# A change to a kernel

A Trainium2 kernel in raw Bass. Each change is traced through the code before it is run; then its result is given, and at the end why.

## The reference

~~~python
import jax, jax.numpy as jnp
from jax import lax
import numpy as np
D_MODEL = 1024
BATCH = 1
SEQ = 2048
DEPTH = 1
CTX_LEN = 256
GRID_W = 64
EXPAND = 2
MIX_WIDTH = EXPAND * D_MODEL
HGRN_WIDTH = MIX_WIDTH // 2
FOURIER_WIDTH = MIX_WIDTH - HGRN_WIDTH
HGRN_HEAD_DIM = 128
HGRN_HEADS = HGRN_WIDTH // HGRN_HEAD_DIM
FOURIER_GROUPS = 4
FOURIER_GROUP_DIM = FOURIER_WIDTH // FOURIER_GROUPS
IN_WIDTH = 5 * HGRN_WIDTH + 2 * FOURIER_WIDTH
CHUNK = 32
POS_BASE = 10000.0
EPS = 1e-6
F_MIN = 1e-6
kernel_name = "hybrid_hgrn2_fnet_prefix"
F32 = jnp.float32
def rmsnorm(x, w):
    xf = x.astype(F32)
    y = xf * lax.rsqrt(jnp.mean(xf * xf, axis=-1, keepdims=True) + EPS)
    return (y * w.astype(F32)).astype(x.dtype)
def sincos_2d(length, dim):
    rows = length // GRID_W
    row = jnp.repeat(jnp.arange(rows, dtype=F32), GRID_W)
    col = jnp.tile(jnp.arange(GRID_W, dtype=F32), rows)
    quarter = dim // 4
    omega = jnp.power(POS_BASE, -jnp.arange(quarter, dtype=F32) / quarter)
    def axis_code(p):
        ang = p[:, None] * omega[None, :]
        return jnp.concatenate([jnp.sin(ang), jnp.cos(ang)], axis=-1)
    return jnp.concatenate([axis_code(row), axis_code(col)], axis=-1)
def to_heads(t):
    return t.reshape(t.shape[:-1] + (HGRN_HEADS, HGRN_HEAD_DIM))
def split_proj(p):
    a = HGRN_WIDTH
    return jnp.split(p, [a, 2 * a, 3 * a, 4 * a, 5 * a, 5 * a + FOURIER_WIDTH], axis=-1)
def layer_lower_bounds(lower_bounds):
    p = jax.nn.softmax(lower_bounds.astype(F32), axis=1)
    return jnp.cumsum(p, axis=1) - p[:, :1]
def forget_gate(z, lb):
    z = z.astype(F32)
    lb = lb.reshape(HGRN_HEADS, HGRN_HEAD_DIM)
    k = (1.0 - lb) * jax.nn.sigmoid(-z)
    log_f = jnp.log(jnp.maximum(1.0 - k, F_MIN))
    return k, log_f
def chunk_scan(q, k, v, log_f, s0):
    b_, length, h, _ = q.shape
    dv = v.shape[-1]
    n = length // CHUNK
    def blocks(t):
        return t.reshape(b_, n, CHUNK, h, t.shape[-1]).transpose(1, 0, 3, 2, 4)
    tri = jnp.tril(jnp.ones((CHUNK, CHUNK), dtype=bool))[:, :, None]
    def step(state, inp):
        qc, kc, vc, gc = inp
        bcum = jnp.cumsum(gc, axis=2)
        o_inter = jnp.einsum("bhtd,bhde->bhte", qc * jnp.exp(bcum), state)
        rel = jnp.where(tri, bcum[:, :, :, None, :] - bcum[:, :, None, :, :], 0.0)
        decay = jnp.where(tri, jnp.exp(rel), 0.0)
        scores = jnp.einsum("bhtd,bhsd,bhtsd->bhts", qc, kc, decay)
        o_intra = jnp.einsum("bhts,bhse->bhte", scores, vc)
        b_end = bcum[:, :, -1:, :]
        state = state * jnp.exp(b_end)[:, :, 0, :, None] + jnp.einsum(
            "bhsd,bhse->bhde", kc * jnp.exp(b_end - bcum), vc)
        return state, o_inter + o_intra
    s_final, o = lax.scan(step, s0, (blocks(q), blocks(k), blocks(v), blocks(log_f)))
    return o.transpose(1, 0, 3, 2, 4).reshape(b_, length, h, dv), s_final
def final_state(k, v, log_f):
    bcum = jnp.cumsum(log_f, axis=1)
    w = k * jnp.exp(bcum[:, -1:] - bcum)
    return jnp.einsum("bthd,bthe->bhde", w, v)
def fourier_mix(u, w_four, b_four):
    b_, length, _ = u.shape
    ug = u.astype(F32).reshape(b_, length, FOURIER_GROUPS, FOURIER_GROUP_DIM)
    spec = jnp.fft.fftn(ug, axes=(1, 3), norm="ortho").real
    y = jnp.einsum("blgc,gcd->blgd", spec, w_four.astype(F32)).reshape(b_, length, FOURIER_WIDTH)
    return (y + b_four.astype(F32)).astype(u.dtype)
def mix_stream(h, w_in, lb_f, lb_b, s0_f, s0_b, hn_w, w_four, b_four, w_out):
    p = h @ w_in
    i_in, z_f, z_b, q_in, gate_a, u_f, gate_f = split_proj(p)
    v = to_heads(i_in).astype(F32)
    q = jax.nn.silu(to_heads(q_in).astype(F32))
    k_f, g_f = forget_gate(to_heads(z_f), lb_f)
    k_b, g_b = forget_gate(to_heads(z_b), lb_b)
    o_f, s_f = chunk_scan(q, k_f, v, g_f, s0_f)
    flip = lambda t: jnp.flip(t, axis=1)
    o_b, s_b = chunk_scan(flip(q), flip(k_b), flip(v), flip(g_b), s0_b)
    o = o_f + flip(o_b)
    o = o * lax.rsqrt(jnp.mean(o * o, axis=-1, keepdims=True) + EPS)
    o = o * hn_w.astype(F32).reshape(HGRN_HEADS, HGRN_HEAD_DIM)
    y_a = o.reshape(h.shape[:-1] + (HGRN_WIDTH,)).astype(h.dtype) * jax.nn.silu(gate_a)
    y_f = fourier_mix(u_f, w_four, b_four) * jax.nn.silu(gate_f)
    out = jnp.concatenate([y_a, y_f], axis=-1) @ w_out
    return out, s_f, s_b
def context_final_states(h, w_in, lb_f, lb_b):
    p = h @ w_in[:, :3 * HGRN_WIDTH]
    i_in, z_f, z_b = jnp.split(p, [HGRN_WIDTH, 2 * HGRN_WIDTH], axis=-1)
    v = to_heads(i_in).astype(F32)
    k_f, g_f = forget_gate(to_heads(z_f), lb_f)
    k_b, g_b = forget_gate(to_heads(z_b), lb_b)
    flip = lambda t: jnp.flip(t, axis=1)
    return final_state(k_f, v, g_f), final_state(flip(k_b), flip(v), flip(g_b))
def setup_inputs(seed: int = 0) -> dict:
    key = jax.random.key(seed)
    ks = jax.random.split(key, 14)
    d = D_MODEL
    nrm = lambda k, s: jax.random.normal(k, s, dtype=F32)
    return {
        "x": nrm(ks[0], (BATCH, SEQ, d)),
        "c": nrm(ks[1], (BATCH, d)),
        "ctx": nrm(ks[2], (BATCH, CTX_LEN, d)),
        "c_ctx": nrm(ks[3], (d,)),
        "norm_w": 1.0 + 0.02 * nrm(ks[4], (DEPTH, d)),
        "w_ada": 0.5 * d ** -0.5 * nrm(ks[5], (DEPTH, d, 3 * d)),
        "b_ada": 0.01 * nrm(ks[6], (DEPTH, 3 * d)),
        "w_in": d ** -0.5 * nrm(ks[7], (DEPTH, d, IN_WIDTH)),
        "lower_bounds": 1.0 + 0.1 * nrm(ks[8], (2, DEPTH, HGRN_WIDTH)),
        "hgrn_norm_w": 1.0 + 0.02 * nrm(ks[9], (DEPTH, HGRN_WIDTH)),
        "w_fourier": FOURIER_GROUP_DIM ** -0.5 * nrm(ks[10], (DEPTH, FOURIER_GROUPS, FOURIER_GROUP_DIM, FOURIER_GROUP_DIM)),
        "b_fourier": 0.01 * nrm(ks[11], (DEPTH, FOURIER_WIDTH)),
        "w_out": MIX_WIDTH ** -0.5 * nrm(ks[12], (DEPTH, MIX_WIDTH, d)),
        "final_norm_w": 1.0 + 0.02 * nrm(ks[13], (d,)),
    }
def reference(x, c, ctx, c_ctx, norm_w, w_ada, b_ada, w_in, lower_bounds, hgrn_norm_w,
              w_fourier, b_fourier, w_out, final_norm_w):
    b_, length, d = x.shape
    x = x + sincos_2d(length, d).astype(x.dtype)[None]
    lbs = layer_lower_bounds(lower_bounds)
    sc = jax.nn.silu(c)
    scc = jax.nn.silu(c_ctx)
    zero = jnp.zeros((b_, HGRN_HEADS, HGRN_HEAD_DIM, HGRN_HEAD_DIM), dtype=F32)
    for l in range(DEPTH):
        shift, scale, gate = jnp.split(sc @ w_ada[l] + b_ada[l], 3, axis=-1)
        shift_c, scale_c, gate_c = jnp.split(scc @ w_ada[l] + b_ada[l], 3, axis=-1)
        hc = rmsnorm(ctx, norm_w[l]) * (1.0 + scale_c) + shift_c
        if l < DEPTH - 1:
            out_c, s_f, s_b = mix_stream(hc, w_in[l], lbs[0, l], lbs[1, l], zero, zero,
                                         hgrn_norm_w[l], w_fourier[l], b_fourier[l], w_out[l])
        else:
            s_f, s_b = context_final_states(hc, w_in[l], lbs[0, l], lbs[1, l])
        hx = rmsnorm(x, norm_w[l]) * (1.0 + scale[:, None]) + shift[:, None]
        out_x, _, _ = mix_stream(hx, w_in[l], lbs[0, l], lbs[1, l], s_f, s_b,
                                 hgrn_norm_w[l], w_fourier[l], b_fourier[l], w_out[l])
        x = x + gate[:, None] * out_x
        if l < DEPTH - 1:
            ctx = ctx + gate_c * out_c
    return rmsnorm(x, final_norm_w)
_drawn_inputs = setup_inputs
def setup_inputs(seed=0):
    import zlib
    import numpy as np
    out = dict(_drawn_inputs(seed))
    spreads = {}
    factors = {'ctx': 51.148,
     'c_ctx': 64.0,
     'norm_w': 8.0,
     'b_ada': 8.0,
     'hgrn_norm_w': 27.864,
     'b_fourier': 51.017,
     'final_norm_w': 7.815}
    for name, (base, spread) in spreads.items():
        noise = np.random.default_rng([zlib.crc32(name.encode()), seed]).standard_normal(out[name].shape)
        drawn = base * np.exp(spread * noise) if base else spread * noise
        out[name] = __import__('jax').numpy.asarray(drawn.astype(out[name].dtype))
    for name, factor in factors.items():
        out[name] = (out[name] * factor).astype(out[name].dtype)
    return out
~~~

## The kernel

This version passes the check below. Parts that the changes do not touch are left out, as marked.

~~~python
from contextlib import ExitStack
import concourse.bass as bass
import numpy as np
from concourse import mybir
from concourse.alu_op_type import AluOpType as ALU
F32 = mybir.dt.float32
F32R = mybir.dt.float32r
U8 = mybir.dt.uint8
ACT = mybir.ActivationFunctionType
AX = mybir.AxisListType
P = 128
D = 1024
SEQ = 2048
CTX = 256
GRID_W = 64
KT = D // P
HEADS = 8
HG = HEADS * P
FG = 4
FC = 256
# ... lines 21 to 23 left out
GRP = 512
NG = SEQ // GRP
TPG = GRP // P
# ... lines 27 to 34 left out
def after(n):
    return n + 1
def row_on_all(ap_1d, n):
    return ap_1d.rearrange("(o n) -> o n", o=1).to_broadcast([P, n])
class Room:
# ... lines 40 to 51 left out
    def sb(self, name, shape, dt=F32):
        return self.stack.enter_context(self.nc.sbuf_tensor(f"{self.stage}_{name}", shape, dt))
    def ps(self, name, shape=(P, GRP), dt=F32):
# ... lines 55 to 67 left out
def constants(nc, masks_in, ident, masks):
    with Room(nc, "const") as r:
        wide = r.sb("wide", [P, 2, MASKED, P])
        cleared, ident_done, masks_here, masks_done = (r.sem(n) for n in ("cleared", "ident_done", "masks_here", "masks_done"))
# ... lines 72 to 85 left out
def modulation(nc, conds, w_ada, b_ada, b_ada_cols, norm_w_cols, bounds_cols, ident, mod_mul, mod_add, one_minus_lb, gate_row):
    AB = 3 * D // GRP
    GB = 2 * D // GRP
    with Room(nc, "mod") as r:
# ... lines 90 to 97 left out
        gate = r.sb("gate", [1, D])
# ... lines 99 to 168 left out
def hidden(nc, stage, src, tiles, stream, row_code, col_code, mod_mul, mod_add, ident, h_hi, h_lo):
# ... lines 170 to 174 left out
    with Room(nc, stage) as r:
# ... lines 176 to 183 left out
        ps = [[r.ps(f"ps{b}{i}", [P, KT // 2, P]) for i in range(2)] for b in range(2)]
# ... lines 185 to 204 left out
        with nc.Block() as block:
# ... lines 206 to 224 left out
            def _(v):
# ... lines 226 to 236 left out
                def split(i, b):
                    t = i * RING + b
                    at = bass.ds(t * P, P)
                    v.wait_ge(modulated, after(t + 1))
                    nc.vector.tensor_copy(h_hi[:, :, at], h[b % 2][:]).then_inc(split_hi, 1)
                    v.wait_ge(split_hi, after(t + 1))
                    nc.vector.tensor_tensor(h_lo[:, :, at], h[b % 2][:], h_hi[:, :, at].bitcast(F32), ALU.subtract).then_inc(split_done, 1)
# ... lines 244 to 293 left out
def context(nc, w_in, one_minus_lb, ident, h_hi, h_lo, states):
    CT = CTX // P
    TURNS = HEADS // 2
    with Room(nc, "ctx") as r:
        def two(name, shape, dt=F32):
# ... lines 299 to 306 left out
        key, gate, suffix = two_by_direction("key", [P, CTX]), two_by_direction("gate", [P, CTX]), two_by_direction("suffix", [P, CTX])
# ... lines 308 to 323 left out
        with nc.Block() as block:
# ... lines 325 to 335 left out
            def _(act):
# ... lines 337 to 340 left out
                def leave_banks(i, s):
                    h = 2 * i + s
                    for d in range(2):
                        act.wait_ge(z_done, after(2 * h + d + 1))
                        nc.scalar.activation(key[s][d][:], ps_z[d][:], ACT.Sigmoid, scale=-1.0).then_inc(sig_done, 1)
# ... lines 346 to 375 left out
            def _(pe):
# ... lines 377 to 392 left out
                def finish(i, s):
                    h = 2 * i + s
                    for d in range(2):
                        pe.wait_ge(weighed, after(2 * h + d + 1))
                        pe.wait_ge(turned_copied, after(2 * h))
                        for t in range(CT):
                            last = nc.tensor.transpose(ps_kt[d][:, t, :], key[s][d][:, t * P:(t + 1) * P], ident[:])
# ... lines 400 to 418 left out
            def _(v):
                def split_low(i, s):
                    for n, j in enumerate(PARTS[s]):
                        v.wait_ge(hi_done, after(5 * i + 3 * s + n + 1))
                        nc.vector.tensor_tensor(lo[s][j][:], raw[s][j][:], hi[s][j][:].bitcast(F32), ALU.subtract).then_inc(lo_done[s], 1)
                def weigh(i, s):
                    h = 2 * i + s
                    for d in range(2):
                        v.wait_ge(sig_done, after(2 * h + d + 1))
                        nc.vector.tensor_scalar(key[s][d][:], key[s][d][:], one_minus_lb[:, d, bass.ds(h, 1)], None,
                                                ALU.mult).then_inc(key_done, 1)
                    for d in range(2):
                        v.wait_ge(key_done, after(2 * h + d + 1))
                        nc.vector.tensor_scalar(gate[s][d][:], key[s][d][:], -1.0, 1.0, ALU.mult, ALU.add).then_inc(gate_raw, 1)
                    for d in range(2):
                        v.wait_ge(gate_raw, after(4 * h + d + 1))
                        nc.vector.tensor_scalar(gate[s][d][:], gate[s][d][:], F_MIN, None, ALU.max).then_inc(gate_raw, 1)
                    for d in range(2):
                        v.wait_ge(gate_raw, after(4 * h + 3 + d))
                        if d == 0:
                            out, data = suffix[s][0][:, CTX - 2::-1], gate[s][0][:, CTX - 1:0:-1]
                        else:
                            out, data = suffix[s][1][:, 1:CTX], gate[s][1][:, 0:CTX - 1]
                        nc.vector.tensor_tensor_scan(out, data, ones[:, 0:CTX - 1], 1.0, ALU.mult, ALU.mult).then_inc(scan_done, 1)
                    for d in range(2):
                        v.wait_ge(scan_done, after(2 * h + d + 1))
                        nc.vector.tensor_tensor(key[s][d][:], key[s][d][:], suffix[s][d][:], ALU.mult).then_inc(weighed, 1)
# ... lines 446 to 462 left out
def natural(nc, w_in, h_hi, h_lo, value_rows, gate_rows_a):
    W = 256
    STORE = 4
    TURNS = HG // W
    FILLS = NT // 2
    with Room(nc, "nat") as r:
# ... lines 469 to 472 left out
        ps = [[r.ps(f"ps{b}{i}", [P, 2, W]) for i in range(4)] for b in range(2)]
        w_here, hi_done, lo_done, product, evacuated = ([r.sem(f"{n}{b}") for b in range(2)] for n in
                                                        ("w_here", "hi_done", "lo_done", "product", "evacuated"))
# ... lines 476 to 480 left out
        with nc.Block() as block:
# ... lines 482 to 488 left out
            def _(v):
                with v.Fori(0, TURNS) as i:
                    for b in range(2):
                        v.wait_ge(w_here[b], after((i + 1) * DMA))
                        v.wait_ge(product[b], after(i * FILLS))
# ... lines 494 to 497 left out
            def _(pe):
                with pe.Fori(0, TURNS) as i:
                    for b in range(2):
                        pe.wait_ge(lo_done[b], after(i + 1))
                        for fill in range(FILLS):
                            pe.wait_ge(evacuated[b], after(i * FILLS + max(fill - 3, 0)))
                            for u in range(2):
                                t = 2 * fill + u
                                for k in range(KT):
                                    last = mm3(nc, ps[b][fill % 4][:, u, :], h_hi[:, k, t * P:(t + 1) * P],
                                               h_lo[:, k, t * P:(t + 1) * P], hi[b][:, k, :], lo[b][:, k, :], k == 0, k == KT - 1)
                            last.then_inc(product[b], 1)
            @block.scalar
            def _(act):
                with act.Fori(0, TURNS) as i:
                    for b in range(2):
                        for fill in range(FILLS):
                            o, first = fill // 2 % 2, 2 * fill % STORE
                            act.wait_ge(product[b], after(i * FILLS + fill + 1))
                            if first == 0:
                                act.wait_ge(stored[o], after((i * 4 + 2 * b + fill // 4) * DMA))
                            nc.scalar.activation(out[o][:, first:first + 2, :], ps[b][fill % 4][:],
                                                 funcs[b]).then_inc(evacuated[b], 1)
                            if first:
                                act.wait_ge(evacuated[b], after(i * FILLS + fill + 1))
                                t = 2 * fill - first
# ... lines 524 to 526 left out
PIECES = {
    "query": (COL_Q, ACT.Silu, 1.0),
# ... lines 529 to 533 left out
OF_NEXT = ("query", "key_f", "key_b")
OF_THIS = ("gate_f", "wave")
def first_head(nc, w_in, h_hi, h_lo, scratch):
    with Room(nc, "first") as r:
# ... lines 538 to 542 left out
        ps = [r.ps(f"ps{i}") for i in range(4)]
        w_here = [r.sem(f"w_here{j}") for j in range(n)]
        hi_done, lo_done, product, evacuated = (r.sem(s) for s in ("hi_done", "lo_done", "product", "evacuated"))
        stored = [r.sem(f"stored{j}") for j in range(n)]
        w_view = w_in[0].rearrange("(k p) n -> p k n", p=P)
        with nc.Block() as block:
            @block.sync
            def _(sp):
                for j, name in enumerate(OF_NEXT):
# ... lines 552 to 561 left out
            def _(pe):
                for j in range(n):
                    pe.wait_ge(lo_done, j + 1)
                    for g in range(NG):
                        if j:
                            pe.wait_ge(evacuated, (j - 1) * NG + g + 1)
                        for k in range(KT):
                            last = mm3(nc, ps[g][:], hi[j][:, k, :], lo[j][:, k, :], h_hi[:, k, g * GRP:(g + 1) * GRP],
                                       h_lo[:, k, g * GRP:(g + 1) * GRP], k == 0, k == KT - 1)
                        last.then_inc(product, 1)
            @block.scalar
            def _(act):
                for j, name in enumerate(OF_NEXT):
                    if j >= 2:
                        act.wait_ge(stored[j - 2], DMA)
                    for g in range(NG):
                        act.wait_ge(product, j * NG + g + 1)
                        nc.scalar.activation(out[j % 2][:, g * GRP:(g + 1) * GRP], ps[g][:], PIECES[name][1],
                                             scale=PIECES[name][2]).then_inc(evacuated, 1)
                    act.wait_ge(evacuated, (j + 1) * NG)
# ... lines 582 to 603 stand in the diff
    with Room(nc, "head") as r:
        raw = r.sb("raw", [P, KT, P])
        hi = [r.sb(f"hi{b}", [P, KT, P], F32R) for b in range(2)]
        lo = [r.sb(f"lo{b}", [P, KT, P], F32R) for b in range(2)]
        projected = [r.sb(f"projected{b}", [P, GRP]) for b in range(2)]
# ... lines 609 to 617 stand in the diff
        o = [r.sb(f"o{d}", [P, TPG, P]) for d in range(2)]
        ps_proj = [r.ps(f"ps_proj{b}") for b in range(2)]
        ps = [[r.ps(f"ps{d}{i}", [P, TPG, P]) for i in range(3)] for d in range(2)]
        w_here = r.sem("w_here", from_zero=True)
        hi_done, lo_done = r.sem("hi_done"), r.sem("lo_done")
# ... lines 623 to 625 left out
        cleared = r.sem("cleared")
        product = [r.sem(f"product{d}") for d in range(2)]
        operand = [r.sem(f"operand{d}") for d in range(2)]
        gated = [r.sem(f"gated{d}") for d in range(2)]
        totalled = [r.sem(f"totalled{d}") for d in range(2)]
        copied = [r.sem(f"copied{d}") for d in range(2)]
# ... lines 632 to 634 left out
        o_copied = [r.sem(f"o_copied{d}") for d in range(2)]
# ... lines 636 to 639 left out
        def meeting(ap, d, size):
            lead = "p t" if len(ap.shape) == 3 else "p"
            both = ap.rearrange(f"{lead} (n two b) -> {lead} n two b", two=2, b=size)
            return both[:, :, :, 1 - d, :] if len(ap.shape) == 3 else both[:, :, 1 - d, :]
        def group_of(d, g):
            return g if d == 0 else NG - 1 - g
        def in_time(ap, d):
# ... lines 647 to 656 stand in the diff
        def halves_at(g, slot, last):
            n = g * PER_STEP + slot
            return n if n < 2 * NG * len(pieces(0, last)) else None
        def next_step(h, g):
            return (h, g + 1) if g < NG - 1 else (h + 1, 0)
        r.start_at_one()
        with nc.Block() as block:
            @block.gpsimd
            def _(pool):
                for d in range(2):
                    pool.memset(score[d][:], 0.0).then_inc(cleared, 1)
                def turn(h, last):
                    for j, (name, head) in enumerate(pieces(h, last)):
                        pool.wait_ge(lo_done, after(5 * h + j))
                        pool.dma_start(raw[:], w_view[:, :, bass.ds(PIECES[name][0] + head * P, P)]).then_inc(w_here, DMA)
                with pool.Fori(0, HEADS - 1) as h:
                    turn(h, False)
                turn(HEADS - 1, True)
            @block.sync
            def _(sp):
                def start_state(h):
                    for d in range(2):
                        sp.wait_ge(chained[d], after(CHAIN * NG * h))
                        sp.dma_start(state[d][:, TPG, :], states[d][bass.ds(h * P, P), :]).then_inc(start_here[d], DMA)
                def load(h, g):
                    for d in range(2):
                        t = group_of(d, g) * GRP
                        sem, b = loaded[d][g % 2], g % 2
                        sp.dma_start(query[d][b][:], scratch["query"][bass.ds(h * P, P), t:t + GRP]).then_inc(sem, DMA)
                        sp.dma_start(key[d][b][:], scratch[key_names[d]][bass.ds(h * P, P), t:t + GRP]).then_inc(sem, DMA)
                        sp.dma_start(value[d][b][:], value_rows[t:t + GRP, bass.ds(h * P, P)].rearrange("(t p) n -> p t n", p=P)
                                     ).then_inc(sem, DMA)
                def turn(h, last):
                    start_state(h)
                    for g in range(NG):
                        if g == NG - 1 and last:
                            break
                        for d in range(2):
                            sp.wait_ge(product[d], after(PROD * (NG * h + g)))
# ... lines 696 to 706 left out
            def _(pe):
                def project_half(h, last, g, slot):
                    n = halves_at(g, slot, last)
                    if n is None:
                        return
                    unit, half = n // 2, n % 2
                    j, group = unit // NG, unit % NG
                    b = PIECE_SLOT[j]
                    if group == 0 and half == 0:
                        pe.wait_ge(lo_done, after(5 * h + j + 1))
                    if half == 0:
                        if unit < 2:
                            pe.wait_ge(proj_copied, after(20 * h))
                        else:
                            pe.wait_ge(proj_copied, after(20 * h + unit - 1))
                    for k in range(half * KT // 2, (half + 1) * KT // 2):
                        done = mm3(nc, ps_proj[unit % 2][:], hi[b][:, k, :], lo[b][:, k, :],
                                   h_hi[:, k, group * GRP:(group + 1) * GRP], h_lo[:, k, group * GRP:(group + 1) * GRP],
                                   k == 0, k == KT - 1)
                    if half == 1:
                        done.then_inc(proj_done, 1)
                def tile(ap, t):
                    return ap[:, t * P:(t + 1) * P]
                def step(h, g, last):
                    n, b = NG * h + g, g % 2
                    project_half(h, last, g, 0)
                    for d in range(2):
# ... lines 734 to 759 stand in the diff
                                    s, q = slice(s * size, (s + 1) * size), slice(q * size, (q + 1) * size)
# ... lines 761 to 777 stand in the diff
                    project_half(h, last, g, 9)
                    for d in range(2):
                        pe.wait_ge(copied[d], after(MASKED * n + MASKED))
                        pe.wait_ge(chained[d], after(CHAIN * n + TPG))
                        for t in range(TPG):
                            before = t if d == 0 else TPG - 1 - t
                            nc.tensor.matmul(ps[d][2][:, t, :], score[d][:, t, :], value[d][b][:, t, :], start=True, stop=False)
                            done = nc.tensor.matmul(ps[d][2][:, t, :], tile(query[d][b], t), state[d][:, before, :], start=False, stop=True)
                        done.then_inc(product[d], 1)
                pe.wait_ge(cleared, 5)
                with pe.Fori(0, HEADS - 1) as h:
                    for g in range(NG):
                        step(h, g, False)
                for g in range(NG):
                    step(HEADS - 1, g, True)
            @block.scalar
            def _(act):
                def split_high(h, j):
# ... lines 796 to 803 left out
                def evacuate(h, last, g, slot):
# ... lines 805 to 815 left out
                    act.dma_start(scratch[name][bass.ds(head * P, P), group * GRP:(group + 1) * GRP],
# ... lines 817 to 819 left out
                def step(h, g, last):
# ... lines 821 to 823 left out
                    for d in range(2):
                        act.wait_ge(product[d], after(PROD * n + KEYS_T))
                        nc.scalar.activation(key_t[d][:], ps[d][0][:], ACT.Copy).then_inc(key_t_copied[d], 1)
# ... lines 827 to 829 left out
                    for d in range(2):
                        act.wait_ge(product[d], after(PROD * n + OUT))
                        act.wait_ge(o_stored[d], after(n * DMA))
                        nc.scalar.activation(o[d][:], ps[d][2][:], ACT.Copy).then_inc(o_copied[d], 1)
                    for d in range(2):
                        act.wait_ge(o_copied[d], after(n + 1))
                        t = group_of(d, g) * GRP
                        act.dma_start(o_rows[d][t:t + GRP, bass.ds(h * P, P)].rearrange("(t p) n -> p t n", p=P),
# ... lines 838 to 850 left out
            def _(v):
                def split_low(h, j):
                    v.wait_ge(hi_done, after(5 * h + j + 1))
                    b = PIECE_SLOT[j]
                    nc.vector.tensor_tensor(lo[b][:], raw[:], hi[b][:].bitcast(F32), ALU.subtract).then_inc(lo_done, 1)
# ... lines 856 to 868 stand in the diff
                    for d in range(2):
                        if part == 0:
                            v.wait_ge(loaded[d][b], after((2 * h + g // 2 + 1) * LOADS * DMA))
                            nc.vector.tensor_scalar(key[d][b][:], key[d][b][:], one_minus_lb[:, d, bass.ds(h, 1)], None,
                                                    ALU.mult).then_inc(gated[d], 1)
                        elif part == 1:
                            v.wait_ge(gated[d], after(GATED * n + 1))
                            nc.vector.tensor_scalar(gate[d][:], key[d][b][:], -1.0, 1.0, ALU.mult, ALU.add).then_inc(gated[d], 1)
# ... lines 877 to 922 stand in the diff
                        v.wait_ge(chained[d], after(CHAIN * n))
                        if g == 0:
                            v.wait_ge(start_here[d], after((h + 1) * DMA))
                        v.wait_ge(product[d], after(PROD * n + 1))
                        nc.vector.tensor_copy(state[d][:, 0, :], state[d][:, TPG, :]).then_inc(chained[d], 1)
                    for j in range(TPG):
                        for d in range(2):
                            t = j if d == 0 else TPG - 1 - j
                            v.wait_ge(chained[d], after(CHAIN * n + j + 1))
                            if j == 0:
                                v.wait_ge(product[d], after(PROD * n + INC))
                                v.wait_ge(totalled[d], after(TOT * n + TOT))
                            nc.vector.scalar_tensor_tensor(state[d][:, j + 1, :], state[d][:, j, :], total_of(d, P)[:, j:j + 1],
                                                           ps[d][1][:, t, :], ALU.mult, ALU.add).then_inc(chained[d], 1)
                    if g == NG - 1 and not last:
                        split_low(h + 1, 0)
                    if not ends:
                        first_operands(*next_step(h, g))
                def turn(h, last):
                    for g in range(NG):
                        step(h, g, last)
                for d in range(2):
# ... lines 945 to 951 stand in the diff
                    turn(h, False)
                turn(HEADS - 1, True)
HALF, QUART = SEQ // 2, SEQ // 4
QT = QUART // P
def wave_tables():
# ... lines 957 to 968 left out
def fourier(nc, tables_in, chan_in, sign_cols_in, sign_row_in, w_fourier, b_cols_in, wave, gate_f, y_f):
    CC = FC // P
    with Room(nc, "four") as r:
# ... lines 972 to 990 left out
        ps_y = [r.ps(f"ps_y{a}") for a in range(4)]
        ps_p = [r.ps(f"ps_p{i}", [P, 2, FC]) for i in range(2)]
        ps_w = [r.ps(f"ps_w{i}", [P, CC, FC]) for i in range(2)]
# ... lines 994 to 998 left out
        y_done, sine_copied, combined, top_done, top_copied, gated = (r.sem(n) for n in
                                                                     ("y_done", "sine_copied", "combined", "top_done", "top_copied", "gated"))
# ... lines 1001 to 1008 left out
        with nc.Block() as block:
            @block.sync
            def _(sp):
                def load_u(at):
                    sp.dma_start(u[:], wave[bass.ds(at, FC), :].rearrange("(c p) t -> p c t", p=P)).then_inc(u_here, DMA)
                def load_w(at):
                    sp.dma_start(w[:], w_fourier[bass.ds(at, FC), :].rearrange("(c p) d -> p c d", p=P)).then_inc(w_here, DMA)
                def load_g(at, c):
                    sp.dma_start(g[c][:], gate_f[bass.ds(at, P), :]).then_inc(g_here[c], DMA)
                def turn(n, last):
                    at = [n * FC + c * P for c in range(CC)] if last else [sp.snap(n * FC + c * P) for c in range(CC)]
# ... lines 1020 to 1025 left out
                    for c in range(CC):
                        sp.wait_ge(gated, after(2 * n + c + 1))
                        sp.dma_start(y_f[bass.ds(at[c], P), :], g[c][:]).then_inc(stored[c], DMA)
# ... lines 1029 to 1034 left out
                for dst, src in small:
                    sp.dma_start(dst[:], src).then_inc(small_here, DMA)
# ... lines 1037 to 1051 left out
            def _(v):
                def fold(n):
# ... lines 1054 to 1058 left out
                    for a, op in enumerate((ALU.add, ALU.subtract, ALU.subtract, ALU.add)):
                        src = once[a // 2]
                        nc.vector.tensor_tensor(array(u, a), src[:, :, 0:QUART], src[:, :, HALF:QUART:-1], op).then_inc(fold_done, 1)
# ... lines 1062 to 1066 left out
                def turn(n, last):
# ... lines 1068 to 1077 left out
                    for c in range(CC):
                        m = 2 * n + c
                        for odd in range(2):
                            v.wait_ge(sine_copied, after(2 * m + odd + 1))
                            v.wait_ge(y_done, after(4 * m + 2 * odd + 1))
                            v.wait_ge(gated, after(m))
# ... lines 1084 to 1093 left out
                        nc.vector.scalar_tensor_tensor(g[c][:], y[:], b_cols[:, bass.ds(2 * n + c, 1)], g[c][:],
                                                       ALU.add, ALU.mult).then_inc(gated, 1)
# ... lines 1096 to 1113 left out
            def _(act):
# ... lines 1115 to 1118 left out
                def turn(n, last):
# ... lines 1120 to 1133 left out
                    for c in range(CC):
# ... lines 1135 to 1140 left out
                        act.wait_ge(gated, after(m))
# ... lines 1142 to 1158 left out
            def _(pe):
                pe.wait_ge(small_here, after(len(small) * DMA))
                pe.wait_ge(signs_ready, after(1))
                with pe.Fori(0, FG) as n:
                    pe.wait_ge(w_here, after((n + 1) * DMA))
                    pe.wait_ge(top_copied, after(2 * n))
                    for i in range(2):
                        for m in range(CC):
                            for k in range(CC):
                                done = nc.tensor.matmul(ps_w[i][:, m, :], chan[:, i, k, m * P:(m + 1) * P], w[:, k, :],
                                                        start=k == 0, stop=k == CC - 1)
                        done.then_inc(w_done, 1)
# ... lines 1171 to 1173 left out
                    for k in range(CC):
                        done = nc.tensor.matmul(ps_w[0][0:1, 0, :], once[0][:, k, QUART:QUART + 1], cw[:, k, :],
                                                start=k == 0, stop=k == CC - 1)
                    done.then_inc(mid_done, 1)
                    for f in range(8):
                        a = f // 2
                        pe.wait_ge(p_lo_done, after(8 * n + max(f - 1, 0)))
                        for t in range(2):
                            for k in range(CC):
                                at = slice(a * QUART + (f % 2 * 2 + t) * P, a * QUART + (f % 2 * 2 + t + 1) * P)
                                done = mm3(nc, ps_p[f % 2][:, t, :], fold_hi[:, k, at], fold_lo[:, k, at],
                                           cw_hi[:, a // 2, k, :], cw_lo[:, a // 2, k, :], k == 0, k == CC - 1)
                        done.then_inc(p_done, 1)
                    pe.wait_ge(table_lo_done, after(4))
                    for c in range(CC):
# ... lines 1189 to 1192 left out
                        for a in (0, 2, 1, 3):
# ... lines 1194 to 1199 left out
                            for t in range(QT):
                                done = mm3(nc, ps_y[a][:], p_hi[a][:, t, ch], p_lo[a][:, t, ch], tab_hi[a][:, t, :], tab_lo[a][:, t, :],
                                           t == 0, t == QT - 1 and a != 0)
                            if a == 0:
                                done = nc.tensor.matmul(ps_y[0][:], mid[0:1, ch], sign_row[0:1, :], start=False, stop=True)
                            done.then_inc(y_done, 1)
# ... lines 1206 to 1211 left out
def output(nc, ident, x_rows, row_code, col_code, w_out, o_rows, gate_rows_a, y_f, gate_row, hgrn_cols_in, final_norm_w, out_rows):
    KO = MIX // P
    H = D // 2
    with Room(nc, "out") as r:
# ... lines 1216 to 1251 left out
        with nc.Block() as block:
# ... lines 1253 to 1263 left out
            def _(sp):
                with sp.Fori(0, NT // 2) as i:
                    for b in range(2):
# ... lines 1267 to 1276 left out
                        for half in range(2):
                            sp.dma_start(row[half * GRID_W:(half + 1) * GRID_W, :],
                                         row_code[codes[half], :].to_broadcast([GRID_W, H])).then_inc(x_here[b], DMA)
# ... lines 1280 to 1283 left out
            def _(v):
                def front(i, b):
# ... lines 1286 to 1302 left out
                    inv = stat[:, 2, :].rearrange("p (h o) -> p h o", o=1).to_broadcast([P, HEADS, P])
# ... lines 1304 to 1438 left out
def program(nc, x, ctx, w_ada, b_ada, w_in, w_fourier, w_out, final_norm_w, conds, b_ada_cols, norm_w_cols, bounds_cols,
# ... lines 1440 to 1448 left out
    with Room(nc, "all") as r:
        ident = r.sb("ident", [P, P])
        with Room(nc, "hidden") as s:
            masks = s.sb("masks", [P, 2, MASKED, P], U8)
# ... lines 1453 to 1504 left out
~~~

## The check

Each version is built for the chip and then run in the instruction-level simulator with its race detector on. The run must end, and the outputs must be finite and agree with the reference within bounds. A version can fail by a data race, a semaphore race, a deadlock, NaN or inf, wrong values, a read of memory that it has not written, or a refusal by the build. The simulator fills memory that was never written with NaN and refuses most reads of bytes that still belong to an earlier tile. The race detector takes semaphore waits and drains, with what follows from them, as order. Queue order serves between TensorE's matmuls and transposes, except in the row-tile case below; on another engine it does not order a compute instruction's write after an earlier compute instruction's read, whatever the distance. It also counts as data races, when nothing orders them, two engines on one PSUM bank and 32-partition quadrant, reads included; two matmuls from different row tiles of one tiling mode into one bank and quadrant; and two Pool instructions in which different Q7 cores both read or both write the same 16 partitions, the cores being counted from each operand's start partition. A wait on an engine's compute instruction covers its earlier compute instructions. Most reads of SBUF or PSUM bytes last written under another tensor's name are refused, padding included.

## Change 1, to the kernel above

~~~diff
--- before.py
+++ after.py
@@ -582,22 +582,23 @@
                     act.dma_start(scratch[name][0:P, :], out[j % 2][:]).then_inc(stored[j], DMA)
                 for j in range(n):
                     act.wait_ge(stored[j], DMA)
-LEVELS = (1, 2, 4, 8, 16, 32, 64)
-MASKED = 5
+BASE = 8
+MID = BASE // 2
+LEVELS = (BASE, 16, 32, 64)
+MASKED = 3
 def score_masks():
     s, t = np.arange(P)[:, None], np.arange(P)[None, :]
     masks = np.zeros((P, 2, MASKED, P), np.float32)
     for d in range(2):
         a, b = (s, t) if d == 0 else (P - 1 - s, P - 1 - t)
-        for i, n in enumerate(LEVELS[:MASKED - 1]):
-            masks[:, d, i] = (b // n % 2 == 1) & (a // n == b // n - 1)
-        masks[:, d, 0] += a == b
+        masks[:, d, 0] = (a // BASE == b // BASE) & (a <= b)
+        masks[:, d, 1] = (b // BASE % 2 == 1) & (a // BASE == b // BASE - 1)
         masks[:, d, MASKED - 1] = a // 16 < b // 16
     return masks
 def heads(nc, w_in, one_minus_lb, ident, masks, h_hi, h_lo, states, value_rows, scratch, o_rows):
-    PROD, OPS, GATED, CHAIN, TOT = 10, 8, 4, 5, 7
-    KEYS_T, INC, OUT = 8, 9, 10
-    BANK_OF = (0, 2, 1, 0, 2, 2, 2)
+    PROD, OPS, GATED, CHAIN, TOT = 8, 6, 7, 5, 5
+    KEYS_T, INC, OUT = 6, 7, 8
+    BANK_OF = (1, 2, 2, 2)
     PIECE_SLOT = (0, 1, 0, 1, 0)
     HALVES = 2 * NG * len(PIECE_SLOT)
     PER_STEP = HALVES // NG
@@ -609,9 +610,9 @@
         query = [[r.sb(f"query{d}{b}", [P, GRP]) for b in range(2)] for d in range(2)]
         key = [[r.sb(f"key{d}{b}", [P, GRP]) for b in range(2)] for d in range(2)]
         value = [[r.sb(f"value{d}{b}", [P, TPG, P]) for b in range(2)] for d in range(2)]
-        first_key = [r.sb(f"first_key{d}", [P, GRP]) for d in range(2)]
+        inverse = [r.sb(f"inverse{d}", [P, GRP]) for d in range(2)]
         gate = [r.sb(f"gate{d}", [P, GRP]) for d in range(2)]
-        total = [r.sb(f"total{d}", [P, GRP]) for d in range(2)]
+        total = [r.sb(f"total{d}", [P, 2 * GRP // BASE]) for d in range(2)]
         score = [r.sb(f"score{d}", [P, TPG, P]) for d in range(2)]
         key_t = [r.sb(f"key_t{d}", [P, TPG, P]) for d in range(2)]
         state = [r.sb(f"state{d}", [P, TPG + 1, P]) for d in range(2)]
@@ -647,10 +648,10 @@
             return ap if d == 0 else ap[:, ::-1]
         def ordered(ap, d, b):
             return in_time(ap, d).rearrange("p (n two b) -> p n two b", two=2, b=b)
+        def in_blocks(ap, d):
+            return in_time(ap, d).rearrange("p (n e) -> p n e", e=BASE)
         def total_of(d, b):
-            if b == 1:
-                return in_time(gate[d][:], d)
-            at = GRP - 2 * GRP // b
+            at = 2 * GRP // BASE - 2 * GRP // b
             return total[d][:, at:at + GRP // b]
         def pieces(h, last):
             return ([] if last else [(name, h + 1) for name in OF_NEXT]) + [(name, h) for name in OF_THIS]
@@ -734,26 +735,25 @@
                         pe.wait_ge(loaded[d][b], after((2 * h + g // 2 + 1) * LOADS * DMA))
                         pe.wait_ge(operand[d], after(OPS * n + 1))
                         for t in range(TPG):
-                            done = nc.tensor.matmul(ps[d][0][:, t, :], tile(first_key[d], t), tile(query[d][b], t), start=True, stop=True)
+                            done = nc.tensor.matmul(ps[d][0][:, t, :], tile(key[d][b], t), tile(query[d][b], t), start=True, stop=True)
                         done.then_inc(product[d], 1)
                     project_half(h, last, g, 1)
-                    for i in range(1, 5):
+                    project_half(h, last, g, 2)
+                    for i in range(2):
                         for d in range(2):
-                            pe.wait_ge(operand[d], after(OPS * n + 1 + i))
-                            if i == 1:
-                                pe.wait_ge(o_copied[d], after(n))
-                            elif i == 2:
+                            pe.wait_ge(operand[d], after(OPS * n + 2 + i))
+                            if i == 0:
                                 pe.wait_ge(chained[d], after(CHAIN * n))
                             else:
-                                pe.wait_ge(copied[d], after(MASKED * n + i - 2))
+                                pe.wait_ge(o_copied[d], after(n))
                             for t in range(TPG):
                                 done = nc.tensor.matmul(meeting(ps[d][BANK_OF[i]][:, t, :], d, LEVELS[i]), tile(key[d][b], t),
                                                         meeting(tile(query[d][b], t), d, LEVELS[i]), start=True, stop=True)
                             done.then_inc(product[d], 1)
-                        project_half(h, last, g, 1 + i)
-                    for i, size in ((5, 32), (6, 64)):
+                        project_half(h, last, g, 3 + i)
+                    for i, size in ((2, 32), (3, 64)):
                         for d in range(2):
-                            pe.wait_ge(operand[d], after(OPS * n + 1 + i))
+                            pe.wait_ge(operand[d], after(OPS * n + 2 + i))
                             for t in range(TPG):
                                 for pair in range(P // (2 * size)):
                                     s, q = (2 * pair, 2 * pair + 1) if d == 0 else (2 * pair + 1, 2 * pair)
@@ -761,17 +761,18 @@
                                     done = nc.tensor.matmul(ps[d][2][s, t, q], tile(key[d][b], t)[:, s], tile(query[d][b], t)[:, q],
                                                             start=True, stop=True)
                             done.then_inc(product[d], 1)
-                        project_half(h, last, g, 1 + i)
+                        project_half(h, last, g, 3 + i)
+                    project_half(h, last, g, 7)
                     for d in range(2):
                         pe.wait_ge(operand[d], after(OPS * n + OPS))
-                        pe.wait_ge(copied[d], after(MASKED * n + 4))
+                        pe.wait_ge(copied[d], after(MASKED * n + 1))
                         for t in range(TPG):
                             done = nc.tensor.transpose(ps[d][0][:, t, :], tile(key[d][b], t), ident[:])
                         done.then_inc(product[d], 1)
                     project_half(h, last, g, 8)
                     for d in range(2):
                         pe.wait_ge(key_t_copied[d], after(n + 1))
-                        pe.wait_ge(copied[d], after(MASKED * n + 3))
+                        pe.wait_ge(copied[d], after(MASKED * n + 2))
                         for t in range(TPG):
                             done = nc.tensor.matmul(ps[d][1][:, t, :], key_t[d][:, t, :], value[d][b][:, t, :], start=True, stop=True)
                         done.then_inc(product[d], 1)
@@ -856,13 +857,13 @@
                 def split_due(g, level, last):
                     for j in range(0, len(pieces(0, last)) - 1):
                         half = 2 * NG * j + 2
-                        if (half // PER_STEP, max(1, min(half % PER_STEP, 7))) == (g, level):
+                        if (half // PER_STEP, max(1, min(half % PER_STEP - 2, 4))) == (g, level):
                             return j + 1
                     return None
                 def copy_scores(d, c, bank):
                     dst, mask, src = score[d][:], masks[:, d, c:c + 1, :], ps[d][bank][:]
-                    if 0 < c < MASKED - 1:
-                        dst, mask, src = (meeting(ap, d, LEVELS[c]) for ap in (dst, mask, src))
+                    if c == 1:
+                        dst, mask, src = (meeting(ap, d, BASE) for ap in (dst, mask, src))
                     nc.vector.copy_predicated(dst, mask.to_broadcast(list(dst.shape)), src).then_inc(copied[d], 1)
                 def prepare(h, g, part):
                     n, b = NG * h + g, g % 2
@@ -877,46 +878,62 @@
                         elif part == 2:
                             v.wait_ge(gated[d], after(GATED * n + 2))
                             nc.vector.tensor_scalar(gate[d][:], gate[d][:], F_MIN, None, ALU.max).then_inc(gated[d], 1)
-                        elif part == 3 + d:
-                            v.wait_ge(gated[d], after(GATED * n + 3))
-                            nc.vector.reciprocal(ordered(first_key[d][:], d, 1)[:, :, 1, :], ordered(gate[d][:], d, 1)[:, :, 1, :]
+                        elif part < 3 + MID - 1:
+                            far = part - 2
+                            f = in_blocks(gate[d][:], d)
+                            here = f[:, :, MID - 1 - far:MID + far + 1:2 * far + 1]
+                            nearer = f[:, :, MID - far:MID + far:2 * far - 1]
+                            v.wait_ge(gated[d], after(GATED * n + part))
+                            nc.vector.tensor_tensor(here, here, nearer, ALU.mult).then_inc(gated[d], 1)
+                        elif part == 3 + MID - 1 + d:
+                            v.wait_ge(gated[d], after(GATED * n + 3 + MID - 1))
+                            nc.vector.reciprocal(in_blocks(inverse[d][:], d)[:, :, 1:BASE], in_blocks(gate[d][:], d)[:, :, 1:BASE]
                                                  ).then_inc(gated[d], 1)
                 def first_operands(h, g):
                     n, b = NG * h + g, g % 2
                     for d in range(2):
-                        ks, first, qs, f = (ordered(ap[:], d, 1) for ap in (key[d][b], first_key[d], query[d][b], gate[d]))
-                        v.wait_ge(gated[d], after(GATED * n + 4))
-                        nc.vector.tensor_copy(first[:, :, 0, :], ks[:, :, 0, :])
-                        nc.vector.tensor_tensor(first[:, :, 1, :], first[:, :, 1, :], ks[:, :, 1, :], ALU.mult)
-                        nc.vector.tensor_tensor(qs[:, :, 1, :], qs[:, :, 1, :], f[:, :, 1, :], ALU.mult).then_inc(operand[d], 1)
+                        qs, ks, f, inv = (in_blocks(ap[:], d) for ap in (query[d][b], key[d][b], gate[d], inverse[d]))
+                        v.wait_ge(gated[d], after(GATED * n + GATED))
+                        nc.vector.tensor_tensor(qs[:, :, 0:MID - 1], qs[:, :, 0:MID - 1], inv[:, :, 1:MID], ALU.mult)
+                        nc.vector.tensor_tensor(qs[:, :, MID:BASE], qs[:, :, MID:BASE], f[:, :, MID:BASE], ALU.mult)
+                        nc.vector.tensor_tensor(ks[:, :, 0:MID - 1], ks[:, :, 0:MID - 1], f[:, :, 1:MID], ALU.mult)
+                        nc.vector.tensor_tensor(ks[:, :, MID:BASE], ks[:, :, MID:BASE], inv[:, :, MID:BASE], ALU.mult).then_inc(operand[d], 1)
                 def step(h, g, last):
                     n, b = NG * h + g, g % 2
                     ends = last and g == NG - 1
+                    for d in range(2):
+                        qs, ks, f = (in_blocks(ap[:], d) for ap in (query[d][b], key[d][b], gate[d]))
+                        v.wait_ge(product[d], after(PROD * n + 1))
+                        v.wait_ge(operand[d], after(OPS * n + 1))
+                        nc.vector.tensor_tensor(qs, qs, f[:, :, 0:1].to_broadcast([P, GRP // BASE, BASE]), ALU.mult)
+                        nc.vector.tensor_tensor(ks, ks, f[:, :, BASE - 1:BASE].to_broadcast([P, GRP // BASE, BASE]), ALU.mult
+                                                ).then_inc(operand[d], 1)
+                        nc.vector.tensor_tensor(total_of(d, BASE), f[:, :, 0], f[:, :, BASE - 1], ALU.mult).then_inc(totalled[d], 1)
+                    for d in range(2):
+                        copy_scores(d, 0, 0)
                     for i, size in enumerate(LEVELS):
                         for d in range(2):
                             qs, ks = ordered(query[d][b][:], d, size), ordered(key[d][b][:], d, size)
                             tot = total_of(d, size).rearrange("p (n two o) -> p n two o", two=2, o=1)
                             shape = [P, GRP // (2 * size), size]
-                            v.wait_ge(product[d], after(PROD * n + 1 + i))
-                            v.wait_ge(operand[d], after(OPS * n + 1 + i))
-                            if i:
-                                v.wait_ge(totalled[d], after(TOT * n + i))
-                            else:
-                                nc.vector.tensor_tensor(qs[:, :, 0, :], qs[:, :, 0, :], tot[:, :, 0, :], ALU.mult)
+                            v.wait_ge(product[d], after(PROD * n + 2 + i))
+                            v.wait_ge(operand[d], after(OPS * n + 2 + i))
+                            v.wait_ge(totalled[d], after(TOT * n + 1 + i))
                             nc.vector.tensor_tensor(qs[:, :, 1, :], qs[:, :, 1, :], tot[:, :, 0, :].to_broadcast(shape), ALU.mult)
                             nc.vector.tensor_tensor(ks[:, :, 0, :], ks[:, :, 0, :], tot[:, :, 1, :].to_broadcast(shape),
                                                     ALU.mult).then_inc(operand[d], 1)
-                            v.wait_ge(copied[d], after(MASKED * n + min(i, MASKED - 1)))
                             nc.vector.tensor_tensor(total_of(d, 2 * size), tot[:, :, 0, 0], tot[:, :, 1, 0],
                                                     ALU.mult).then_inc(totalled[d], 1)
-                        if i < MASKED - 1:
+                        if i == 0:
                             for d in range(2):
-                                copy_scores(d, i, BANK_OF[i])
-                        if 1 <= i <= 5 and not ends:
-                            prepare(*next_step(h, g), i - 1)
+                                copy_scores(d, 1, BANK_OF[0])
+                        if not ends:
+                            prepare(*next_step(h, g), 2 * i)
                         due = split_due(g, i + 1, last)
                         if due is not None:
                             split_low(h, due)
+                        if not ends:
+                            prepare(*next_step(h, g), 2 * i + 1)
                     for d in range(2):
                         copy_scores(d, MASKED - 1, 2)
                     for d in range(2):
@@ -945,7 +962,7 @@
                     nc.vector.memset(ps[d][2][:], 0.0).then_inc(cleared, 1)
                 v.wait_ge(cleared, 5)
                 split_low(0, 0)
-                for part in range(5):
+                for part in range(GATED + 1):
                     prepare(0, 0, part)
                 first_operands(0, 0)
                 with v.Fori(0, HEADS - 1) as h:
~~~

### Trace

1. The hunks, in order.
 - `LEVELS` becomes (8, 16, 32, 64), `MASKED` 3. Mask 0 is the causal triangle in 8-blocks, mask 1 meets neighbouring 8-blocks, mask 2 is `a // 16 < b // 16`.
 - Constants: `PROD` 8, `OPS` 6, `GATED` 7, `CHAIN` 5, `TOT` 5, `BANK_OF` (1, 2, 2, 2).
 - SBUF: `inverse` replaces `first_key`; `total` shrinks to 128 columns.
 - `in_blocks` is added and `total_of` starts at base 8.
 - TensorE: one base product in bank 0, then bank 1, then three levels in bank 2; new `project_half` slots and waits.
 - VectorE: new `split_due` slots, `copy_scores`, `prepare` parts, `first_operands`, and base-restoring operations. The `copied` wait inside the level loop goes away.
 - Start-up runs `range(GATED + 1)` parts.

2. Are the prefix products right? Block indices are 0..7 and MID = 4.
 - Part 3 has far = 1: `here` is 2:6:3, so {2, 5}, and `nearer` is {3, 4}. Part 4 gives {1, 6} from {2, 5}. Part 5 gives {0, 7} from {1, 6}.
 - So f[0] = f0..f3 and f[7] = f4..f7. Waits are 7n+3, 7n+4, 7n+5, each met by the part before.
 - The reciprocal waits for 7n+6 and raises to 7n+7, in part 6 for d = 0 and part 7 for d = 1. It writes inverse 1..7; reads are 1:4 and 4:8. Index 0 is never read, so no unwritten byte is met.

3. Does the scaling restore? Query 0 becomes q/(f1f2f3), and times f[0] gives q·f0. Query 7 becomes q·f4..f7·f0..f3. Key 7 becomes k/(f4..f7), and times f[7] gives k. Key 0 gets f1..f3, then f4..f7. All are the decays wanted. The totals start at 0, 64, 96, 112, 120 and end at 124 of 128.

4. Could the range break? With `F_MIN` 1e-6 an early query can grow by 1e18 and a late key by 1e24. Their product can pass the fp32 limit, but only where the source lies after MID and the target before it, or across blocks. Both are outside mask 0. `copy_predicated` selects rather than multiplies, so an infinity in bank 0 stays out of `score`. The transpose then overwrites the bank. This is a residual risk, not an established failure.

5. TensorE and counters.
 - Product: base 1, levels 2 to 5, transpose 6 = `KEYS_T`, increment 7 = `INC`, output 8 = `OUT`.
 - Operand: `first_operands` 1, restore 2, levels 3 to 6 = `OPS`. Level i on TensorE waits for 6n+2+i, which is the matching scale.
 - Totalled: 1, then 2 to 5. All agree with `TOT`. For n = 0, 1 and 31 only the multiples change.

6. Banks. Bank 1 at i = 0 waits for `chained` 5n, past its last reads. Bank 2 at i = 1 waits for `o_copied` n. The transpose into bank 0 waits for `copied` 3n+1, which is copy 0. The increment into bank 1 waits for 3n+2, copy 1. Output into bank 2 waits for 3n+3. Copy 1 reads bank 1 after product 8n+2; copy 2 reads bank 2 after 8n+5. No bank is shared at once. For coverage of mask 2, size 16 fills pairs inside a 32-block, size 32 inside a 64-block, size 64 the rest.

7. Do the slots deadlock? Slots 0, 1, 2, 3, 4, 5, 6, 7, 8, 9 each occur once. `split_due` gives (0,1), (1,1), (1,4), (2,4). Piece 3 reuses slot 1 after half 15, group 1 slot 5. TensorE reaches it once operand is 6n+4, before VectorE's level-4 split. Piece 4 reuses slot 0 after half 23, group 2 slot 3. These are reachable. The ScalarE lines for `split_high` are left out.

8. Is `gate` overwritten early? Part 1 for the next step writes `gate` after level 0. Level 0 waits for `totalled` 5n+1 on both directions, and that increment comes from the last `gate` reader. Closed. `inverse` and `total` are rewritten after the wait for `operand` from `first_operands`, which covers the older reads.

9. Are the VectorE copies into `score` ordered? In the old code `v.wait_ge(copied[d], after(MASKED*n + min(i, MASKED - 1)))` stood in level i, so copy i-1 had completed before copy i. It is removed.
 - In the new order, for each d, copy 0 writes all of `score[d]` and raises `copied` to 3n+1. Level 0 follows, then copy 1 writes the `meeting` half of the same `score[d]`.
 - Level 0 waits for product 8n+2, operand 6n+2 and totalled 5n+1.
 - Operand 6n+2 and totalled 5n+1 are raised by restore operations issued before copy 0, so they do not cover it.
 - Product 8n+2 comes from TensorE, which waited for operand 6n+2 and `chained` 5n, both before copy 0. Its first `copied` wait is at the transpose, product 6.
 - The projection waits on `proj_copied` and `lo_done` concern other work in the printed lines.

10. Concretely at n = 0, d = 0: copy 0 touches 4×128 columns of `score[0]`, and copy 1 touches the odd 8-blocks of those columns. The level-0 arithmetic between them is VectorE work with no wait on it. The Trainium skill's VectorE page says the drain does not secure a dependency on the same engine, though it measured an intervening operation hiding a stale read. The stated detector takes waits and drains as order, and grants queue order to TensorE only. A predicated destination, whose unselected elements survive, makes the overlap a write against an access to that destination.

11. Copy 1 to copy 2 is different. Level 2 waits for operand 6n+4, raised by level 1 after copy 1, and that covers it. Copy 2 of step n and copy 0 of step n+1 are separated by the `first_operands` wait. Only copy 0 against copy 1 stays open, in both directions and every step.

12. Forecast: arithmetic, counters and banks hold together. The certain opening is the pair of `copy_predicated` writes to `score[d]`, which the removed `copied` wait used to order. An overflow in unselected scores ranks behind it. A data race is expected first.

Verdict before the run: it fails with a data race (chance of passing: 22 in 100).

### Result

The version produced NaN or inf.

~~~text
NonfiniteError: head_ps00 has 12 nonfinite elements, 0.018310546875%
~~~

## Trying a fix

Step 4 names this overflow. `head_ps00` is `ps[0][0]`, the base product's bank; its 12 elements pass fp32 before any mask. Scaling `query` exactly down, undone on output, cures it without changing decays. Steps 9 to 11 leave copy 1 unordered after copy 0; a `copied` wait mends that.

~~~diff
--- before.py
+++ after.py
@@ -585,4 +585,5 @@
 BASE = 8
 MID = BASE // 2
+QUERY_SCALE = 2.0 ** -40
 LEVELS = (BASE, 16, 32, 64)
 MASKED = 3
@@ -832,5 +833,5 @@
                         act.wait_ge(product[d], after(PROD * n + OUT))
                         act.wait_ge(o_stored[d], after(n * DMA))
-                        nc.scalar.activation(o[d][:], ps[d][2][:], ACT.Copy).then_inc(o_copied[d], 1)
+                        nc.scalar.activation(o[d][:], ps[d][2][:], ACT.Copy, scale=1.0 / QUERY_SCALE).then_inc(o_copied[d], 1)
                     for d in range(2):
                         act.wait_ge(o_copied[d], after(n + 1))
@@ -871,4 +872,5 @@
                         if part == 0:
                             v.wait_ge(loaded[d][b], after((2 * h + g // 2 + 1) * LOADS * DMA))
+                            nc.vector.tensor_scalar(query[d][b][:], query[d][b][:], QUERY_SCALE, None, ALU.mult)
                             nc.vector.tensor_scalar(key[d][b][:], key[d][b][:], one_minus_lb[:, d, bass.ds(h, 1)], None,
                                                     ALU.mult).then_inc(gated[d], 1)
@@ -927,4 +929,5 @@
                         if i == 0:
                             for d in range(2):
+                                v.wait_ge(copied[d], after(MASKED * n + 1))
                                 copy_scores(d, 1, BANK_OF[0])
                         if not ends:
~~~

The worst factor 1e42 becomes about 1e30, leaving room for query size and 128 terms. Scores and the state term are both linear in `query`, so one scale on the output copy restores them. The query scaling precedes part 0's `gated` increment, which `first_operands` covers. No counter or allocation changes. The `copied` wait needs only copy 0, already issued. Left-out ScalarE slots and underflow of tiny scores remain small risks. Chance of passing: 80 in 100.

The patched version passed the check.

The run confirms that the scaled base product stays finite on the checked inputs and that undoing the scale on the output keeps the values within bounds; the patched version was not run on a chip. It cures the overflow and keeps the change whole. It gives up range at the bottom, where very small scores can underflow, and adds one VectorE operation per direction and step. The `copied` wait was not tested alone.

## Why change 1 failed

The check's list decides: a version fails by "NaN or inf", and the run applied that to a PSUM bank, not only to an output. Before the change, `first_key` carried one reciprocal and no query carried any, so a pair met a single inverse of at most 1e6. On a chip the code points to the checker alone objecting: `copy_predicated` takes only the elements that mask 0 selects, and the transpose overwrites the bank. Not run.

The trace in hindsight. Step 4 had the arithmetic and closed it with "an infinity in bank 0 stays out of `score`". That assumed only outputs count, although the check lists "NaN or inf" as a failure without limiting it to the outputs. Step 12 then called the race certain and ranked the overflow behind it. The order was readable: `product` 8n+1 is raised by the base matmuls, and VectorE waits for it before it issues copy 0, so within one step an overflow there is met before copy 1; the message does not give the step.

Steps 9 and 10 are sound on the missing order: no printed wait separates copy 0 from copy 1 on `score[d]`. Calling it a certain failure went further than the runs show. The message does not report it, and no run took this race to a verdict: the first stopped at the overflow, and the patched version waits for `copied` 3n+1 directly before copy 1.

To carry over. When decay factors are split into inverses on both matmul operands, bound the product for the query and key pairs the matmul computes and compare it with the fp32 limit. Pairs that the mask drops count too where the check inspects intermediates or the mask multiplies.
